# A change to a kernel

A Trainium2 kernel in raw Bass. Each change is traced through the code before it is run; then its result is given, and at the end why.

## The inputs

From the reference program:

~~~python
D_MODEL = 1024
BATCH = 1
SEQ = 512
DEPTH = 2
GRID_W = 64
CTX_LEN = 256
ATTN_HEADS = 4
ATTN_HEAD_DIM = 64
ATTN_V_DIM = 2 * ATTN_HEAD_DIM
ATTN_WIDTH = ATTN_HEADS * ATTN_V_DIM
QK_WIDTH = ATTN_HEADS * 2 * ATTN_HEAD_DIM
POOL_WINDOWS = (2, 4, 8, 16)
POOL_WIDTH = D_MODEL // 4
POOL_GROUP = POOL_WIDTH // len(POOL_WINDOWS)
CONV_WIDTH = D_MODEL // 4
CONV_KERNEL = 31
CONV_PAD = CONV_KERNEL // 2
MIX_WIDTH = ATTN_WIDTH + POOL_WIDTH + CONV_WIDTH
IN_WIDTH = 2 * QK_WIDTH + ATTN_WIDTH + POOL_WIDTH + 2 * CONV_WIDTH
SPLITS = (QK_WIDTH, 2 * QK_WIDTH, 2 * QK_WIDTH + ATTN_WIDTH,
          2 * QK_WIDTH + ATTN_WIDTH + POOL_WIDTH,
          2 * QK_WIDTH + ATTN_WIDTH + POOL_WIDTH + CONV_WIDTH)
FFN_HIDDEN = ((8 * D_MODEL + 3 * 256 - 1) // (3 * 256)) * 256
ROPE_THETA = 10000.0
EPS = 1e-6
BLOCK_Q = 128
DEPTH_2 = 1
V_HEAD_DIM = 128
QK_NOPE_DIM = 128
QK_ROPE_DIM = 64
Q_LORA_RANK = 256
KV_LORA_RANK = 256
MLA_HEADS = D_MODEL // (2 * V_HEAD_DIM)
def setup_inputs(seed=0):
    out = dict(first_inputs(seed))
    for name, value in second_inputs(seed + 1).items():
        if name != "x":
            out[name + "_2"] = value
    return out
def setup_inputs(seed=0):
    import zlib
    import numpy as np
    out = dict(_drawn_inputs(seed))
    spreads = {}
    factors = {'b_mod': 3.061,
     'norm1_g': 8.0,
     'q_norm_g': 8.0,
     'k_norm_g': 8.0,
     'lambda_q1': 6.71,
     'lambda_k1': 8.0,
     'lambda_q2': 27.064,
     'lambda_k2': 2.846,
     'subln_g': 46.277,
     'pool_scale': 8.0,
     'conv_dw_b': 64.0,
     'conv_ln_g': 64.0,
     'conv_ln_b': 64.0,
     'norm2_g': 6.446,
     'ctx_2': 6.376,
     'c_ctx_2': 2.701,
     'b_mod_2': 2.929,
     'g_norm_mix_2': 4.187,
     'g_norm_ffn_2': 16.298,
     'g_q_norm_2': 24.841,
     'w_uq_2': 3.503,
     'g_kv_norm_2': 24.499,
     'lb_fwd_2': 8.0,
     'lb_bwd_2': 8.0,
     'g_hgrn_norm_2': 44.445}
    for name, (base, spread) in spreads.items():
        noise = np.random.default_rng([zlib.crc32(name.encode()), seed]).standard_normal(out[name].shape)
        drawn = base * np.exp(spread * noise) if base else spread * noise
        out[name] = __import__('jax').numpy.asarray(drawn.astype(out[name].dtype))
    for name, factor in factors.items():
        out[name] = (out[name] * factor).astype(out[name].dtype)
    return out
~~~

## The kernel

This version passes the check below. Parts that the changes do not touch are left out, as marked.

~~~python
import math
from contextlib import ExitStack
import numpy as np
import concourse.bass as bass
from concourse import mybir
F32 = mybir.dt.float32
F32R = mybir.dt.float32r
I32 = mybir.dt.int32
ALU = mybir.AluOpType
ACT = mybir.ActivationFunctionType
AXX = mybir.AxisListType.X
P = 128
D = 1024
KD = D // P
LAT, CTX = 512, 256
TOK = LAT + CTX
# ... lines 17 to 22 left out
PAD = TAPS // 2
# ... lines 24 to 26 left out
POOL_LAT, POOL_CTX = WPAD, 3 * WPAD + LAT
CONV_W = PAD + LAT + PAD + CTX + PAD
CONV_LAT, CONV_CTX = PAD, 2 * PAD + LAT
HID = 2816
GROUPS = (6, 6, 6, 4)
MODN = 6 * D // 256
# ... lines 33 to 40 left out
C_ID, C_ONE, C_BLK, C_SWA, C_SWB, C_MF, C_MB, C_INVI, C_INVE, C_EPS, C_N = (
# ... lines 42 to 50 left out
    same = i[:, None] // CHUNK == i[None] // CHUNK
# ... lines 52 to 78 left out
def program(nc, a, out, layers=3):
    n_in = (10, 10, 14)
    base_in, base_out, base_ffn = [], [], []
# ... lines 82 to 89 left out
    parts = [[(0, LAT), (LAT, CTX)] if t == TOK else [(0, LAT)] for t in tok_all]
    units = []
    for l in range(3):
# ... lines 93 to 97 left out
        units.append(us)
    unit_base = [0, len(units[0]), len(units[0]) + len(units[1])]
    comps = (2, 2, 1)
# ... lines 101 to 120 stand in the diff
    w_out = [a["w_out"][0], a["w_out"][1], a["w_out_2"][0]]
    w_gate = [a["w_ffn_in"][0][:, 0:HID], a["w_ffn_in"][1][:, 0:HID], a["w_gate_2"][0]]
    w_up = [a["w_ffn_in"][0][:, HID:2 * HID], a["w_ffn_in"][1][:, HID:2 * HID], a["w_up_2"][0]]
# ... lines 124 to 138 left out
    def in_width(l, b):
        return sum(w for _, w in in_pieces(l, b))
    ctx = ExitStack()
    with ctx:
        def sb(name, shape, dt=F32, scope=ctx):
            return scope.enter_context(nc.sbuf_tensor(name, shape, dt))
        def sem(name):
            return ctx.enter_context(nc.semaphore(name))
        const = sb("const", [P, C_N])
        rot = sb("rot", [P, 2, TOK])
        col_a = sb("col_a", [P, A_ROWS])
        col_b = sb("col_b", [P, P])
        col_c = sb("col_c", [64, 8])
        cond = sb("cond", [P, 2, KD, 2])
        lam = sb("lam", [P, 2])
        lam_exp = sb("lam_exp", [P, 4])
        lam_prod = sb("lam_prod", [64, 4])
# ... lines 156 to 163 stand in the diff
        w_hi = sb("w_hi", [P, 2, 2048], F32R)
        w_lo = sb("w_lo", [P, 2, 2048], F32R)
        pool_wt = sb("pool_wt", [P, 2, P])
        mod_w = sb("mod_w", [P, 2, 2048])
# ... lines 168 to 177 left out
        h_hi = sb("h_hi", [P, KD, TOK], F32R)
# ... lines 179 to 194 left out
        h_lo = sb("h_lo", [P, KD, TOK], F32R)
# ... lines 196 to 210 left out
            v_nat = sb("v_nat", [P, TOK // P, 512], F32, s)
# ... lines 212 to 233 left out
        v_l = v_h
# ... lines 235 to 244 left out
        ps = ctx.enter_context(nc.psum_tensor("ps", [P, 4096], F32))
        ident = const[:, C_ID:C_ID + P]
        ones = const[:, C_ONE:C_ONE + P]
        eps = const[:, C_EPS:C_EPS + 1]
        const_in, vec_in, x_in_done, rot_in = sem("const_in"), sem("vec_in"), sem("x_in_done"), sem("rot_in")
        vec_t, cols_ready, cond_ready = sem("vec_t"), sem("cols_ready"), sem("cond_ready")
        lam_mul, lam_sum, lam_e = sem("lam_mul"), sem("lam_sum"), sem("lam_e")
# ... lines 252 to 258 stand in the diff
        n_sq, n_ss, n_std, n_xg, n_hi, n_h = (sem("n_sq"), sem("n_ss"), sem("n_std"), sem("n_xg"), sem("n_hi"),
                                              sem("n_h"))
        conv_sg = sem("conv_sg")
        p_sq, p_qg, p_ps, p_std, p_done = sem("p_sq"), sem("p_qg"), sem("p_ps"), sem("p_std"), sem("p_done")
        at_s, at_max, at_exp, at_a = sem("at_s"), sem("at_max"), sem("at_exp"), sem("at_a")
        at_t, at_copied, at_pv, at_saved = sem("at_t"), sem("at_copied"), sem("at_pv"), sem("at_saved")
        pad_ready, pool_ready = sem("pad_ready"), sem("pool_ready")
        m_sq, m_ss, m_std, m_o, m_hi, m_lo = (sem("m_sq"), sem("m_ss"), sem("m_std"), sem("m_o"), sem("m_hi"),
                                              sem("m_lo"))
# ... lines 268 to 280 left out
        uq_in, g_silu, m_f, ctx2_landed = sem("uq_in"), sem("g_silu"), sem("m_f"), sem("ctx2_landed")
        act_step, dve_step, pool_step = sem("act_step"), sem("dve_step"), sem("pool_step")
        o_t, o_copied, stored = sem("o_t"), sem("o_copied"), sem("stored")
        block = ctx.enter_context(nc.Block())
        def ffn_blocks(l):
            b, g0 = base_ffn[l], 0
            for g in GROUPS:
# ... lines 288 to 293 stand in the diff
        q_scale = 1.0 / math.sqrt(192)
        @block.sync
        def _(sp):
            sp.dma_start(const[:, :], a["const"]).then_inc(const_in, 16)
# ... lines 298 to 309 left out
            for name, r in (("q_norm_g", B_QG), ("k_norm_g", B_KG)):
                for half in range(2):
                    sp.dma_start(vec_b[r:r + 2, 64 * half:64 * half + 64], a[name]).then_inc(vec_in, 16)
            for i, name in enumerate(("lambda_q1", "lambda_k1", "lambda_q2", "lambda_k2")):
                sp.dma_start(vec_c[2 * i:2 * i + 2, :], a[name]).then_inc(vec_in, 16)
            sp.dma_start(x_in[:, 0:4, :], a["x"][0].rearrange("(t p) d -> p t d", p=P)).then_inc(x_in_done, 16)
            sp.dma_start(x_in[:, 4:6, :], a["ctx"][0].rearrange("(t p) d -> p t d", p=P)).then_inc(x_in_done, 16)
            def load_mod(m):
# ... lines 318 to 324 stand in the diff
                sp.dma_start(mod_bias[0:1, i % 2, :], b_mod[l][cols].rearrange("(o n) -> o n", o=1)
                             ).then_inc(mod_landed[i % 2], 16)
            def load_in(l, b):
                n = base_in[l] + b
                s = n % 2
                if n >= 2:
                    sp.wait_ge(lo_ready, n - 1)
                w = in_width(l, b)
                to = raw[:, s, 0:KD * w].rearrange("p (k n) -> p k n", n=w)
                pieces = in_pieces(l, b)
                at = 0
                for first, width in pieces:
                    src = w_in[l][:, first:first + width].rearrange("(k p) n -> p k n", p=P)
                    if len(pieces) == 2:
                        sp.dma_start(to[:, :, at:at + width], src).then_inc(w_landed[s], 16)
                    else:
                        sp.dma_start(to[:, 0:4, :], src[:, 0:4, :]).then_inc(w_landed[s], 16)
                        sp.dma_start(to[:, 4:8, :], src[:, 4:8, :]).then_inc(w_landed[s], 16)
                    at += width
            def load_cols(n, s, weights, cols, k):
                sp.wait_ge(lo_ready, n - 1)
                to = raw[:, s, 0:k * 256].rearrange("p (k n) -> p k n", n=256)
# ... lines 347 to 352 stand in the diff
            for l in range(layers):
# ... lines 354 to 361 stand in the diff
                    else:
                        sp.wait_ge(pw_ps, 2 * l)
                    for g in range(4):
                        half = 64 * (g % 2)
# ... lines 366 to 372 stand in the diff
                    for k in range(2):
                        src = a["w_uq_2"][0][k * P:(k + 1) * P, :].rearrange("p (h n) -> p h n", h=HEADS)
                        sp.dma_start(w_uq[:, k, 0:512].rearrange("p (h n) -> p h n", h=HEADS), src[:, :, 0:P]).then_inc(uq_in, 16)
                        sp.dma_start(w_uq[:, k, 512:768].rearrange("p (h n) -> p h n", h=HEADS), src[:, :, P:192]
                                     ).then_inc(uq_in, 16)
                        sp.dma_start(w_ukv[:, k, :], a["w_ukv_2"][0][k * P:(k + 1) * P, :]).then_inc(uq_in, 16)
# ... lines 379 to 384 stand in the diff
                            sp.wait_ge(lo_ready, i * 2 + (b_up + s - 1))
                            to = raw[:, s, :].rearrange("p (k n) -> p k n", n=256)
                            cols = bass.ds(i * 256 + (g0 + s) * P, P)
                            for half, weights in ((0, w_gate[l]), (128, w_up[l])):
# ... lines 389 to 394 stand in the diff
                                      bass.ds(i * 512 + 256 * s, 256), g)
            for t in range(4):
                sp.wait_ge(o_copied, 2 * t + 2)
                sp.dma_start(out[0, t * P:(t + 1) * P, :], y_out[:, t, :]).then_inc(stored, 16)
            sp.wait_ge(stored, 64)
# ... lines 400 to 406 stand in the diff
                if u >= 1:
                    pe.wait_ge(at_copied, unit_base[l] + u)
                for k in range(us[u]["nk"] // P):
                    ins = pe.transpose(ps[:, 2048 + P * k:2048 + P * k + P], probs[:, u % 2, 0, P * k:P * k + P], ident)
                ins.then_inc(at_t, 1)
            def times_v(u):
                if not us[u]["last"]:
                    return
                j, nk = pv_number(l, u), us[u]["nk"] // P
                pe.wait_ge(at_copied, unit_base[l] + u + 1)
                if j > pv_base[l]:
                    pe.wait_ge(at_saved, j)
                gw = us[u]["gw"]
                for k in range(nk):
                    ins = pe.matmul(ps[:, 3072:3072 + gw], values(us[u]["k0"] // P + k, us[u]["h"]), probs_t[:, k, 0:gw],
                                    start=(k == 0), stop=(k == nk - 1))
                ins.then_inc(at_pv, 1)
            for u, v in enumerate(us):
                for c in range(nc_):
                    if u >= 1:
                        pe.wait_ge(at_exp, comp_base[l] + nc_ * (u - 1) + c + 1)
                    pieces = [(0, 256)] if v["nk"] == CTX else [(0, 512), (512, 256)]
                    terms = scores(v, c)
                    for k0, kw in pieces:
                        for j, (q, keys) in enumerate(terms):
# ... lines 432 to 446 stand in the diff
        def attention_act(act, l, output):
            us, nc_ = units[l], comps[l]
# ... lines 449 to 470 left out
                    save(u - 2)
# ... lines 472 to 478 stand in the diff
                e0, sm = probs[:, u % 2, 0, 0:nk], small[:, u % 2, :]
                dve.wait_ge(at_exp, comp_base[l] + nc_ * (u + 1))
                link(dve.reciprocal(sm[:, 4:4 + nc_], sm[:, 2:2 + nc_]))
                if nc_ == 2:
                    e1 = probs[:, u % 2, 1, 0:nk]
                    link(dve.tensor_scalar(e1, e1, sm[:, 5:6], lam[:, l:l + 1], ALU.mult, ALU.mult))
                    ins = dve.scalar_tensor_tensor(e0, e0, sm[:, 4:5], e1, ALU.mult, ALU.subtract)
                else:
                    ins = dve.tensor_scalar(e0, e0, sm[:, 4:5], None, ALU.mult)
                ins.then_inc(at_a, 1)
            done = 0
            for u, v in enumerate(us):
                for c in range(nc_):
# ... lines 492 to 500 stand in the diff
                        background(j)
# ... lines 502 to 509 stand in the diff
        def block_floats(n):
            for l in range(3):
                if n < base_out[l]:
# ... lines 513 to 523 left out
        def spans(width):
            return [(0, LAT), (LAT, CTX)] if width == TOK else [(0, LAT)]
        ORDER = [list(range(NCH_LAT, NCH)) + list(range(NCH_LAT)),
                 list(range(NCH - 1, NCH_LAT - 1, -1)) + list(range(NCH_LAT - 1, -1, -1))]
        STATE = [5, 6, 7, 0, 1, 2, 3, 4, 5, 6, 7]
        def state_at(c):
            return 1024 * (c % 2) + P * (c // 2)
        def last_layer_pe(pe, products, products_nat, block_ready):
# ... lines 532 to 610 left out
            for h in range(HEADS):
# ... lines 612 to 615 left out
                for k in range(2):
                    for t0, tw in spans(TOK):
                        at = 1024 * h + t0
# ... lines 619 to 621 left out
            for t in range(TOK // P):
                pe.wait_ge(l_taken, 7 + t)
                for k in range(2):
                    cols = w_ukv[:, k, :].rearrange("p (h n) -> p h n", n=256)[:, :, P:256]
# ... lines 626 to 628 left out
            pe.wait_ge(l_taken, 16)
            def scores(u, c):
# ... lines 631 to 637 stand in the diff
                    pe.wait_ge(m_std, 8 + h - 1)
                pe.matmul(ps[:, 1024 * (h % 2):1024 * (h % 2) + LAT], ones, mix_sq[:, h % 2, :], start=True, stop=True
                          ).then_inc(m_ss, 1)
        def last_layer_act(act, next_hi, split_hi):
            act.wait_ge(lb_diff, 1)
            act.activation(lb[:, :, 0, :], lb[:, :, 1, :], ACT.Sigmoid).then_inc(lb_ready, 1)
            for b in range(14):
                n = base_in[2] + b
                next_hi(n)
                at = 2048 * (n % 2)
# ... lines 648 to 723 left out
        def last_layer_dve(dve, link):
# ... lines 725 to 749 left out
            for h in range(HEADS):
                for d in range(2):
# ... lines 752 to 781 left out
                    for j, c in enumerate(ORDER[d][:-1]):
# ... lines 783 to 786 left out
                        else:
                            frm = g_state[:, P * STATE[j - 1]:P * STATE[j - 1] + P]
# ... lines 789 to 804 left out
            dve.tensor_tensor(kpe[:, :], kpe[:, :], l_tmp[:, 0:TOK], ALU.add).then_inc(l_norm, 1)
            for j in range(2):
                dve.wait_ge(l_up, 7 + j)
                dve.wait_ge(l_norm, 4)
                link(dve.tensor_tensor(l_tmp[:, 0:LAT], ps[:, 2048 + 1024 * j:2048 + 1024 * j + LAT], rot[:, 1, 0:LAT], ALU.mult))
                link(dve.tensor_tensor(q_rope[:, j, :], q_rope[:, j, :], rot[:, 0, 0:LAT], ALU.mult))
# ... lines 811 to 817 stand in the diff
                                  ).then_inc(m_lo, 1)
            for h in range(HEADS):
                dve.wait_ge(m_std, 8 + h + 1)
                link(dve.reciprocal(mix_root[:, h % 2, :], mix_root[:, h % 2, :]))
                dve.scalar_tensor_tensor(hq[:, h, :], hq[:, h, :], col_a[:, A_GHN:A_GHN + 1], mix_root[:, h % 2, :],
                                         ALU.mult, ALU.mult).then_inc(m_o, 1)
# ... lines 824 to 833 left out
        def _(pool):
# ... lines 835 to 838 left out
            steps = [0]
            def link(ins):
# ... lines 841 to 846 stand in the diff
                    split_lo(base_in[l] + b, b, block_floats(base_in[l] + b))
                if l < 2:
                    if l == 0:
                        pool.wait_ge(xt_done, XT_STEPS)
                    else:
                        pool.wait_ge(gemm_done, base_in[l])
# ... lines 853 to 865 left out
                if l < 2:
# ... lines 867 to 870 left out
                    def add(to, frm, t, lo, hi, shift_a, shift_b):
# ... lines 872 to 895 left out
        def _(act):
# ... lines 897 to 930 left out
            for l in range(layers):
# ... lines 932 to 946 left out
                else:
                    for b in range(10):
                        n = base_in[l] + b
# ... lines 950 to 955 stand in the diff
                                                     ACT.Copy)
                            ins.then_inc(psum_free[n % 2], 1)
                        if b >= 8:
                            act.activation(conv_acc[:, b - 8, 0:T], ps[:, bank + 1024:bank + 1024 + T], ACT.Sigmoid
                                           ).then_inc(conv_sg, 1)
# ... lines 961 to 1048 left out
        def _(dve):
            steps = [0]
            def link(ins):
                steps[0] += 1
                ins.then_inc(dve_step, 1)
                dve.wait_ge(dve_step, steps[0])
            def mod_step(m, before):
# ... lines 1056 to 1062 stand in the diff
                                    ps[:, 3840:3844].rearrange("p (e c) -> p e c", c=2)).then_inc(mod_saved, 1)
                if m:
                    dve.tensor_copy(mod_row[:, mod_at[m] % 2, :], ps[0:2, 3584:3840]).then_inc(mod_copied, 1)
            def mod_list(ms):
                for m, before in zip(ms + [None], [None] + ms):
                    mod_step(m, before)
            def norm(ni, gain, mods_needed):
                T = norm_tokens(ni)
                l, which = ni // 2, ni % 2
                if ni < 6:
                    dve.wait_ge(mod_saved, mods_needed)
                    link(dve.scalar_tensor_tensor(gscale[:, :, :], modc[:, l % 2, 24 * which + 8:24 * which + 16, :], 1.0,
                                                  col_a[:, gain:gain + KD].unsqueeze(2).to_broadcast([P, KD, 2]),
                                                  ALU.add, ALU.mult))
                dve.wait_ge(n_std, ni + 1)
                link(dve.reciprocal(rstd[:, 0:T], rstd[:, 0:T]))
                def low(m):
                    dve.wait_ge(n_hi, KD * ni + m + 1)
                    for c, (t0, tw) in enumerate(spans(T)):
# ... lines 1082 to 1096 left out
                    if m >= 1:
                        low(m - 1)
# ... lines 1099 to 1104 stand in the diff
                    for c, (t0, tw) in enumerate(sp_):
                        xt = x[:, bass.ds(pair * 4 + (2 * s + t), 1), t0:t0 + tw].squeeze(1)
                        gate = modc_flat[:, bass.ds(pair * 8 + (96 * (l % 2) + 2 * (chunk + 2 * s + t) + c), 1)]
                        at = 2048 * s + 1024 * t + t0
                        ins = dve.scalar_tensor_tensor(xt, ps[:, at:at + tw], gate, xt, ALU.mult, ALU.add)
                ins.then_inc(psum_free[s], 1)
# ... lines 1111 to 1128 left out
            dve.wait_ge(lam_e, 1)
            for l in range(2):
# ... lines 1131 to 1136 stand in the diff
                    for s in range(4):
                        tt, half = s // 2, s % 2
# ... lines 1139 to 1141 left out
                                        ).then_inc(x_ready, 1)
                norm(2 * l, (A_N1, A_N1 + 8, A_GM)[l], (8, 48, 72)[l])
# ... lines 1144 to 1153 stand in the diff
                        elif b < 8:
                            dve.wait_ge(pad_ready, 2 * l + 2)
                            for t0, tw in parts[l]:
                                at = POOL_CTX if t0 else POOL_LAT
# ... lines 1158 to 1164 stand in the diff
                                                        conv_acc[:, b - 8, t0:t0 + tw], ALU.mult)
                        ins.then_inc(psum_free[n % 2], 1)
# ... lines 1167 to 1193 left out
                    width = CONV_W - 2 * PAD if l == 0 else LAT
                    def conv_tap(j):
                        k, t = j // 2, j % 2
                        w = col_b[:, 62 * l + 2 * k + t:62 * l + 2 * k + t + 1]
                        frm, acc = u_conv[:, t, k:k + width], conv_acc[:, t, 0:width]
# ... lines 1199 to 1201 left out
                        else:
                            dve.wait_ge(c_acc, 2 * TAPS * l + j - 1)
                            ins = dve.scalar_tensor_tensor(acc, frm, w, acc, ALU.mult, ALU.add)
# ... lines 1205 to 1211 stand in the diff
                            for t0, tw in parts[l]:
                                at = POOL_CTX if t0 else POOL_LAT
# ... lines 1214 to 1245 left out
                        ins.then_inc(c_yn, 1)
                    for t in range(2):
# ... lines 1248 to 1262 stand in the diff
                            tile = bass.ds(i * 2 + s, 1)
# ... lines 1264 to 1271 left out
        def _(pe):
            def mod_step(m, before):
                if before:
                    pe.wait_ge(mod_copied, mod_at[before] + 1)
                    for e in range(2):
                        ins = pe.matmul(ps[:, 3840 + 2 * e:3842 + 2 * e], mod_row[:, mod_at[before] % 2, P * e:P * e + P],
                                        ident[0:2, 0:2], start=True, stop=True)
                    if not m:
                        ins.then_inc(mod_cols, 1)
                if m:
                    l, j = m
                    i = mod_at[m]
                    if i and not before:
                        pe.wait_ge(mod_saved, i)
                    pe.wait_ge(mod_landed[i % 2], 32 * (i // 2 + 1))
                    for k in range(KD):
                        pe.matmul(ps[0:2, 3584:3840], cond[:, l // 2, k, :], mod_w[:, i % 2, 256 * k:256 * k + 256],
                                  start=(k == 0), stop=False)
                    pe.matmul(ps[0:2, 3584:3840], ones[0:1, 0:2], mod_bias[0:1, i % 2, :], start=False, stop=True
                              ).then_inc(mod_sum, 1)
# ... lines 1292 to 1294 left out
            def norm(ni, next_block):
                pe.wait_ge(psum_free[0], next_block // 2) if next_block else None
                T = norm_tokens(ni)
                for m in range(KD):
                    pe.wait_ge(n_sq, KD * ni + m + 1)
# ... lines 1300 to 1308 stand in the diff
                    m = cols.stop - cols.start
                    for k in range(k_tiles):
                        if t == 0 and k_ready:
                            k_ready(k)
                        for j, (w, v) in enumerate(((wh, hi), (wh, lo), (wl, hi))):
                            for t0, tw in sp_:
# ... lines 1315 to 1322 stand in the diff
                    for k in range(KD):
# ... lines 1324 to 1329 stand in the diff
                if used is not None:
                    pe.wait_ge(psum_free[s], used)
# ... lines 1332 to 1349 left out
            for l in range(layers):
# ... lines 1351 to 1364 left out
                else:
                    for b in range(10):
                        n = base_in[l] + b
# ... lines 1368 to 1376 stand in the diff
                        w = T if i < 4 else TOK
# ... lines 1378 to 1388 left out
                    pe.wait_ge(p_done, 8 * l + 8)
# ... lines 1390 to 1396 stand in the diff
                        return ins
                    for h in range(HEADS):
# ... lines 1399 to 1401 left out
                        over(ones, lambda t0, tw: qk[:, 4 + h % 2, t0:t0 + tw], 1024 * (h % 2)).then_inc(m_ss, 1)
# ... lines 1403 to 1416 left out
                    pe.wait_ge(m_lo, 8 * l + 5)
                    for t in range(2):
                        pe.wait_ge(c_sq, 2 * l + t + 1)
                        ins = over(ones, lambda t0, tw: qk[:, 4 + t, t0:t0 + tw], 2048, t == 0, t == 1)
# ... lines 1421 to 1440 stand in the diff
                            block_ready(n, s, i + b_down // 2)
                            products(s, g, 256, parts[l], hid_hi, hid_lo,
                                     (lambda k: pe.wait_ge(f_lo, f_base(l, g0) + k + 1)) if s == 0 else None)
# ... lines 1444 to 1448 left out
            for t in range(8):
                if t >= 2:
                    pe.wait_ge(o_copied, t - 1)
                for k in range(4):
                    at = 1024 + 512 * (t % 2) + P * k
# ... lines 1454 to 1476 left out
~~~

## The check

Each version is built for the chip and then run in the instruction-level simulator with its race detector on. The run must end, and the outputs must be finite and agree with the reference within bounds. A version can fail by a data race, a semaphore race, a deadlock, NaN or inf, wrong values, a read of memory that it has not written, or a refusal by the build. The simulator fills memory that was never written with NaN and refuses most reads of bytes that still belong to an earlier tile.

## Change 1, to the kernel above

~~~diff
--- before.py
+++ after.py
@@ -101,20 +101,29 @@
     comp_base = [0, 2 * unit_base[1], 2 * unit_base[2]]
     pv_base = [0, 8, 12]
     mods_first = [(0, j) for j in range(8)]
-    mods_in = [[(0, j) for j in range(8, MODN)] + [(1, j) for j in range(MODN)], [(2, j) for j in range(MODN)], []]
-    if layers == 1:
-        mods_in[0] = mods_in[0][:16]
-    if layers == 2:
-        mods_in[1] = []
-    mod_at = {}
-    for m in mods_first + mods_in[0] + mods_in[1]:
-        mod_at[m] = len(mod_at)
-    mod_lists = [ms[-1] for ms in [mods_first] + mods_in if ms]
-    def unit_mods(l, u):
-        steps = list(zip(mods_in[l] + [None], [None] + mods_in[l])) if mods_in[l] else []
-        k = len(units[l])
-        mine = steps[u * len(steps) // k:(u + 1) * len(steps) // k]
-        return mine[:1], mine[1:]
+    mods_with = {}
+    todo = [(0, j) for j in range(8, MODN)]
+    for b, k in ((1, 2), (2, 2), (3, 2), (4, 2), (5, 2), (6, 1), (7, 1), (8, 2), (9, 2)):
+        mods_with[base_in[0] + b], todo = todo[:k], todo[k:]
+    if layers > 1:
+        for b in range(4):
+            mods_with[base_out[0] + b] = [(1, 2 * b), (1, 2 * b + 1)]
+    todo = [(2, j) for j in range(8)] if layers > 2 else []
+    for b, k in ((1, 1), (2, 2), (3, 2), (4, 2), (5, 1)):
+        mods_with[base_in[1] + b], todo = todo[:k], todo[k:]
+    straight = [(n, m) for n, ms in sorted(mods_with.items()) for m in ms]
+    mod_order = mods_first + [m for n, m in straight if n < base_ffn[0]]
+    mod_order += [(1, j) for j in range(8, MODN)] if layers > 1 else []
+    mod_order += [m for n, m in straight if n >= base_ffn[0]]
+    mod_order += [(2, j) for j in range(8, MODN)] if layers > 2 else []
+    mod_at = {m: i for i, m in enumerate(mod_order)}
+    def mod_both(m):
+        return m[0] == 0 or m[1] < 8
+    mod_block = {m: n for n, m in straight}
+    mod_ops = [0]
+    for m in mod_order:
+        mod_ops.append(mod_ops[-1] + (0 if m in mods_first else 2 * KD if mod_both(m) else KD))
+    FFN_MODS = {0: 8, GROUPS[0]: 8 + GROUPS[0], HID // P - GROUPS[3]: MODN - GROUPS[3]}
     w_mod = [a["w_mod"][0], a["w_mod"][1], a["w_mod_2"][0]]
     b_mod = [a["b_mod"][0], a["b_mod"][1], a["b_mod_2"][0]]
     w_in = [a["w_in"][0], a["w_in"][1], a["w_in_2"][0]]
@@ -156,8 +165,9 @@
         gsub = sb("gsub", [P, 2])
         modc = sb("modc", [P, 2, 48, 2])
         gscale = sb("gscale", [P, KD, 2])
-        mod_row = sb("mod_row", [2, 2, 256])
-        mod_bias = sb("mod_bias", [1, 2, 256])
+        mod_bias = sb("mod_bias", [P, 2, 256])
+        mod_ctx = sb("mod_ctx", [P, 2, 256])
+        mod_row = mod_ctx[0:2, :, :]
         small = sb("small", [P, 2, 8])
         x = sb("x", [P, KD, TOK])
         raw = sb("raw", [P, 2, 2048])
@@ -252,7 +262,7 @@
         xt_done, x_ready = sem("xt_done"), sem("x_ready")
         mod_landed = [sem("mod_landed0"), sem("mod_landed1")]
         mod_sum, mod_copied, mod_cols = sem("mod_sum"), sem("mod_copied"), sem("mod_cols")
-        mod_saved, gs_ready = sem("mod_saved"), sem("gs_ready")
+        mod_saved, mod_mul, bias_clear = sem("mod_saved"), sem("mod_mul"), sem("bias_clear")
         w_landed = [sem("w_landed0"), sem("w_landed1")]
         hi_ready, lo_ready, gemm_done = sem("hi_ready"), sem("lo_ready"), sem("gemm_done")
         psum_free = [sem("psum_free0"), sem("psum_free1")]
@@ -288,6 +298,20 @@
                 yield b, b + g, g0, g
                 b += g + 4
                 g0 += g
+        def ffn_mods(l, g0):
+            return l + 1 < layers and g0 in FFN_MODS
+        def mod_part(ring, part, both):
+            if part and both:
+                return mod_ctx[:, ring, :]
+            return mod_w[:, ring, 1024 * part:1024 * part + 256]
+        MOD_AT = 1792
+        def mod_save(copy, n):
+            ms = mods_with.get(n, [])
+            if ms:
+                l, j = ms[0]
+                at = 2048 * (n % 2) + MOD_AT
+                copy(modc[:, l % 2, 2 * j:2 * (j + len(ms)), :],
+                     ps[:, at:at + 4 * len(ms)].rearrange("p (e c) -> p e c", c=2)).then_inc(mod_saved, len(ms))
         def f_base(l, g0):
             return l * (HID // P) + g0
         ED = 2 * HEADS
@@ -318,7 +342,13 @@
                 l, j = m
                 i = mod_at[m]
                 if i >= 2:
-                    sp.wait_ge(mod_sum, i - 1)
+                    before = mod_order[i - 2]
+                    if before in mods_first:
+                        sp.wait_ge(mod_sum, i - 1)
+                    elif before in mod_block:
+                        sp.wait_ge(gemm_done, mod_block[before] + 1)
+                    else:
+                        sp.wait_ge(gemm_done, base_in[before[0]])
                 cols = slice(256 * j, 256 * j + 256)
                 sp.dma_start(mod_w[:, i % 2, :].rearrange("p (k n) -> p k n", n=256),
                              w_mod[l][:, cols].rearrange("(k p) n -> p k n", p=P)).then_inc(mod_landed[i % 2], 16)
@@ -347,6 +377,7 @@
                 src = weights[:, cols].rearrange("(k p) n -> p k n", p=P)
                 sp.dma_start(to[:, 0:k // 2, :], src[:, 0:k // 2, :]).then_inc(w_landed[s], 16)
                 sp.dma_start(to[:, k // 2:k, :], src[:, k // 2:k, :]).then_inc(w_landed[s], 16)
+            sp.wait_ge(bias_clear, 1)
             for m in mods_first:
                 load_mod(m)
             sp.dma_start(rot[:, :, :], a["rot_a"]).then_inc(rot_in, 16)
@@ -354,8 +385,11 @@
                 if l == 2:
                     sp.wait_ge(gemm_done, base_in[2])
                     sp.dma_start(ctx2_in[:, :, :], a["ctx_2"][0].rearrange("(t p) d -> p t d", p=P)).then_inc(ctx2_landed, 16)
-                for b in range(n_in[l]):
-                    load_in(l, b)
+                for b in range(n_in[l] + 1):
+                    if b < n_in[l]:
+                        load_in(l, b)
+                    for m in mods_with.get(base_in[l] + b - 1, []):
+                        load_mod(m)
                 if l < 2:
                     if l == 0:
                         sp.wait_ge(pad_ready, 1)
@@ -366,7 +400,7 @@
                         sp.dma_start(pool_wt[half:half + 64, g // 2, half:half + 64], a["pool_w"][l][g]).then_inc(pw_in, 16)
                 for b in range(2):
                     load_cols(base_out[l] + b, b, w_out[l], slice(256 * b, 256 * b + 256), KD)
-                for m in mods_in[l]:
+                for m in mods_with.get(base_out[l], []):
                     load_mod(m)
                 if l == 2:
                     sp.wait_ge(g_o, ED)
@@ -379,6 +413,9 @@
                     sp.dma_start(rot[:, :, :], a["rot_b"]).then_inc(rot_in, 16)
                 for b in range(2, 4):
                     load_cols(base_out[l] + b, b % 2, w_out[l], slice(256 * b, 256 * b + 256), KD)
+                for b in range(1, 4):
+                    for m in mods_with.get(base_out[l] + b, []):
+                        load_mod(m)
                 for b_up, b_down, g0, g in ffn_blocks(l):
                     with sp.Fori(0, g // 2) as i:
                         for s in range(2):
@@ -389,6 +426,15 @@
                                 sp.dma_start(to[:, :, half:half + 128],
                                              weights[:, cols].rearrange("(k p) n -> p k n", p=P)
                                              ).then_inc(w_landed[s], 16)
+                            if ffn_mods(l, g0):
+                                j = FFN_MODS[g0]
+                                sp.wait_ge(gemm_done, i * 2 + (b_up + s - 1))
+                                cols = bass.ds(i * 512 + 256 * (j + s), 256)
+                                sp.dma_start(mod_w[:, s, :].rearrange("p (k n) -> p k n", n=256),
+                                             w_mod[l + 1][:, cols].rearrange("(k p) n -> p k n", p=P)
+                                             ).then_inc(mod_landed[s], 16)
+                                sp.dma_start(mod_bias[0:1, s, :], b_mod[l + 1][cols].rearrange("(o n) -> o n", o=1)
+                                             ).then_inc(mod_landed[s], 16)
                     with sp.Fori(0, 2) as i:
                         for s in range(2):
                             load_cols(i * 2 + (b_down + s), s, w_down[l][g0 * P:(g0 + g) * P, :],
@@ -400,7 +446,7 @@
         mix_f = v_nat[:, 0:3, :].rearrange("p a b -> p (a b)").rearrange("p (s t) -> p s t", t=TOK)
         def pv_number(l, u):
             return pv_base[l] + sum(v["last"] for v in units[l][:u])
-        def attention_pe(pe, l, scores, values, mod_step):
+        def attention_pe(pe, l, scores, values):
             us, nc_ = units[l], comps[l]
             def turn(u):
                 pe.wait_ge(at_a, unit_base[l] + u + 1)
@@ -432,15 +478,10 @@
                             ins = pe.matmul(ps[:, 1024 * c + k0:1024 * c + k0 + kw], q, keys(v["k0"] + k0, kw),
                                             start=(j == 0), stop=(j == len(terms) - 1))
                     ins.then_inc(at_s, 1)
-                early, late = unit_mods(l, u)
-                for m, before in early:
-                    mod_step(m, before)
                 if u >= 2:
                     times_v(u - 2)
                 if u >= 1:
                     turn(u - 1)
-                for m, before in late:
-                    mod_step(m, before)
             times_v(len(us) - 2)
             turn(len(us) - 1)
             times_v(len(us) - 1)
@@ -472,7 +513,7 @@
             save(len(us) - 2)
             copy_turned(len(us) - 1)
             save(len(us) - 1)
-        def attention_dve(dve, l, link, mod_step, background):
+        def attention_dve(dve, l, link, background):
             us, nc_ = units[l], comps[l]
             def combine(u):
                 nk = us[u]["nk"]
@@ -492,9 +533,6 @@
                     dve.wait_ge(at_s, comp_base[l] + nc_ * u + c + 1)
                     dve.tensor_reduce(small[:, u % 2, c:c + 1], ps[:, 1024 * c:1024 * c + v["nk"]], AXX, ALU.max, negate=True
                                       ).then_inc(at_max, 1)
-                early, late = unit_mods(l, u)
-                for m, before in early:
-                    mod_step(m, before)
                 if background:
                     upto = (u + 1) * 2 * TAPS // len(us)
                     for j in range(done, upto):
@@ -502,8 +540,6 @@
                     done = upto
                 if u >= 1:
                     combine(u - 1)
-                for m, before in late:
-                    mod_step(m, before)
             combine(len(us) - 1)
         vec_dmas = 14 + 3 + 2 + 1 + 4 + 4
         XT_STEPS = 12
@@ -631,7 +667,7 @@
                 half = slice(64 * (u["h"] % 2), 64 * (u["h"] % 2) + 64)
                 return [(q_nope[:, u["h"], u["q"]:u["q"] + P], lambda k0, kw: k_nope[:, u["h"], k0:k0 + kw]),
                         (q_rope[half, u["h"] // 2, u["q"]:u["q"] + P], lambda k0, kw: kpe[half, k0:k0 + kw])]
-            attention_pe(pe, 2, scores, lambda kt, h: v_l[:, kt, h * P:h * P + P], None)
+            attention_pe(pe, 2, scores, lambda kt, h: v_l[:, kt, h * P:h * P + P])
             for h in range(HEADS):
                 pe.wait_ge(m_sq, 8 + h + 1)
                 if h >= 2:
@@ -811,7 +847,7 @@
                 ins = dve.tensor_tensor(q_rope[:, j, :], q_rope[:, j, :], l_tmp[:, 0:LAT], ALU.add)
                 ins.then_inc(l_turned, 1)
                 dve.wait_ge(l_turned, j + 1)
-            attention_dve(dve, 2, link, None, None)
+            attention_dve(dve, 2, link, None)
             for h in range(HEADS):
                 dve.wait_ge(m_hi, 16 + h + 1)
                 dve.tensor_tensor(h_lo[:, h, 0:LAT], o_mla[:, h, :], h_hi[:, h, 0:LAT].bitcast(F32), ALU.subtract
@@ -841,6 +877,7 @@
                 steps[0] += 1
                 ins.then_inc(pool_step, 1)
                 pool.wait_ge(pool_step, steps[0])
+            pool.memset(mod_bias[:, :, :], 0.0).then_inc(bias_clear, 1)
             pool.memset(pool_wt[:, :, :], 0.0).then_inc(pad_ready, 1)
             for l in range(layers):
                 for b in range(2):
@@ -950,6 +987,7 @@
                         next_hi(n)
                         bank = 2048 * (n % 2)
                         if b < 4:
+                            mod_save(lambda to, frm: act.activation(to, frm, ACT.Copy), n)
                             w = T if b < 2 else TOK
                             for t in range(2):
                                 ins = act.activation(qk[:, 2 * b + t, 0:w], ps[:, bank + 1024 * t:bank + 1024 * t + w],
@@ -1056,7 +1094,7 @@
                 if m:
                     dve.wait_ge(mod_sum, mod_at[m] + 1)
                 else:
-                    dve.wait_ge(mod_cols, mod_lists.index(before) + 1)
+                    dve.wait_ge(mod_cols, 1)
                 if before:
                     l, j = before
                     dve.tensor_copy(modc[:, l % 2, 2 * j:2 * j + 2, :],
@@ -1099,6 +1137,30 @@
                 if ni < 6:
                     low(KD - 1)
             modc_flat = modc[:, :, :, :].rearrange("p a b c -> p (a b c)")
+            modc_lat = modc[:, :, :, 0:1].rearrange("p a b c -> p (a b) c")
+            def mod_multiply(layer, both, ring, landed, base):
+                dve.wait_ge(mod_landed[ring], landed)
+                for step in range(2 * KD if both else KD):
+                    part = 1 - step % 2 if both else step % 2
+                    tile = step // 2 if both else KD // 2 * part + step // 2
+                    c = part if both else 0
+                    w, to = mod_w[:, ring, 256 * tile:256 * tile + 256], mod_part(ring, part, both)
+                    by = cond[:, layer // 2, tile, c:c + 1]
+                    if step >= 2:
+                        dve.wait_ge(mod_mul, base + (step - 1))
+                    elif step == 1 and both:
+                        dve.wait_ge(mod_mul, base + 1)
+                    if step >= 2:
+                        ins = dve.scalar_tensor_tensor(to, w, by, to, ALU.mult, ALU.add)
+                    elif both or step == 0:
+                        ins = dve.scalar_tensor_tensor(to, w, by, mod_bias[:, ring, :], ALU.mult, ALU.add)
+                    else:
+                        ins = dve.tensor_scalar(to, w, by, None, ALU.mult)
+                    ins.then_inc(mod_mul, 1)
+            def mods_multiply(n):
+                for m in mods_with.get(n, []):
+                    i = mod_at[m]
+                    mod_multiply(m[0], mod_both(m), i % 2, 32 * (i // 2 + 1), mod_ops[i])
             def add_to_x(pair, n0, s, l, chunk, sp_):
                 dve.wait_ge(gemm_done, pair * 2 + (n0 + 1))
                 for t in range(2):
@@ -1131,6 +1193,7 @@
                 link(dve.scalar_tensor_tensor(lam[:, l:l + 1], lam_exp[:, l:l + 1], LAMBDA_INIT[l],
                                               lam_exp[:, 2 + l:3 + l], ALU.add, ALU.subtract))
             mod_list(mods_first)
+            dve.wait_ge(cond_ready, 4)
             for l in range(layers):
                 T = tok_all[l]
                 if l == 2:
@@ -1144,10 +1207,16 @@
                 if l == 2:
                     last_layer_dve(dve, link)
                 else:
-                    for b in range(4, 10):
+                    for b in range(10):
                         n = base_in[l] + b
                         bank = 2048 * (n % 2)
+                        mods_multiply(n)
+                        if b < 4:
+                            continue
                         dve.wait_ge(gemm_done, n + 1)
+                        if b >= 8:
+                            dve.wait_ge(conv_sg, 2 * l + b - 7)
+                        mod_save(dve.tensor_copy, n)
                         if b < 6:
                             ins = dve.tensor_copy(v_nat[:, :, 256 * (b - 4):256 * (b - 3)],
                                                   ps[:, bank:bank + 1536].rearrange("p (t n) -> p t n", n=256))
@@ -1158,7 +1227,6 @@
                                 ins = dve.tensor_copy(u_pool[:, b - 6, at:at + tw], ps[:, bank + t0:bank + t0 + tw])
                         else:
                             dve.wait_ge(pad_ready, 2 * l + 3)
-                            dve.wait_ge(conv_sg, 2 * l + b - 7)
                             for t0, tw in parts[l]:
                                 at = CONV_CTX if t0 else CONV_LAT
                                 ins = dve.tensor_tensor(u_conv[:, b - 8, at:at + tw], ps[:, bank + t0:bank + t0 + tw],
@@ -1205,7 +1273,8 @@
                         ins.then_inc(c_acc, 1)
                     for s in range(2):
                         dve.wait_ge(psum_free[s], base_out[l] // 2)
-                    attention_dve(dve, l, link, mod_step, conv_tap)
+                    attention_dve(dve, l, link, conv_tap)
+                    mods_multiply(base_out[l])
                     dve.wait_ge(pool_ready, l + 1)
                     for t in range(2):
                         for win, rows in ((win_s, slice(0, 64)), (win_t, slice(64, 128))):
@@ -1248,15 +1317,27 @@
                         dve.wait_ge(m_hi, 8 * l + 7 + t)
                         dve.tensor_tensor(h_lo[:, 6 + t, 0:T], mix_f[:, t, 0:T], h_hi[:, 6 + t, 0:T].bitcast(F32),
                                           ALU.subtract).then_inc(m_lo, 1)
-                with dve.Fori(0, 2) as i:
-                    for s in range(2):
-                        add_to_x(i, base_out[l] + s, s, l, 16, parts[l])
+                for b in range(4):
+                    if b >= 1:
+                        mods_multiply(base_out[l] + b)
+                    dve.wait_ge(gemm_done, base_out[l] + b + 1)
+                    mod_save(dve.tensor_copy, base_out[l] + b)
+                    add_to_x(b // 2, base_out[l] + b % 2, b % 2, l, 16, parts[l])
                 norm(2 * l + 1, (A_N2, A_N2 + 8, A_GF)[l], (24, 48, 72)[l])
                 for b_up, b_down, g0, g in ffn_blocks(l):
                     with dve.Fori(0, g // 2) as i:
                         for s in range(2):
                             f = i * 2 + (f_base(l, g0) + s)
+                            if ffn_mods(l, g0):
+                                j = FFN_MODS[g0]
+                                m = mod_at[l + 1, j]
+                                mod_multiply(l + 1, False, s, i * 32 + 32 * (m // 2 + 1),
+                                             i * (2 * KD) + (mod_ops[m] + s * KD))
                             dve.wait_ge(f_silu, f + 1)
+                            if ffn_mods(l, g0):
+                                dve.tensor_copy(modc_lat[:, bass.ds(i * 4 + (48 * ((l + 1) % 2) + 2 * (j + s)), 2), :],
+                                                ps[:, 2048 * s + MOD_AT:2048 * s + MOD_AT + 2].unsqueeze(2)
+                                                ).then_inc(mod_saved, 1)
                             dve.tensor_tensor(ffn_h[:, s, 0:T], ffn_sg[:, s, 0:T], ps[:, 2048 * s + 1024:2048 * s + 1024 + T],
                                               ALU.mult).then_inc(psum_free[s], 1)
                             dve.wait_ge(f_hi, f + 1)
@@ -1300,9 +1381,27 @@
                     for t0, tw in spans(T):
                         ins = pe.matmul(ps[:, t0:t0 + tw], ones, sq[:, m % 2, t0:t0 + tw], start=(m == 0), stop=(m == KD - 1))
                     ins.then_inc(n_ss, 1)
+            def mod_part_sum(s, k, ring, both):
+                at = 2048 * s + MOD_AT + 4 * k
+                for e in range(2):
+                    for part in range(2):
+                        to = at + 2 * e + part if both else at + e
+                        ins = pe.matmul(ps[:, to:to + 1], mod_part(ring, part, both)[:, P * e:P * e + P], ones[:, 0:1],
+                                        start=(both or part == 0), stop=(both or part == 1))
+                return ins
+            def mods_sum(n):
+                ms = mods_with.get(n, [])
+                if not ms:
+                    return None
+                def run():
+                    for k, m in enumerate(ms):
+                        pe.wait_ge(mod_mul, mod_ops[mod_at[m] + 1])
+                        ins = mod_part_sum(n % 2, k, mod_at[m] % 2, mod_both(m))
+                    return ins
+                return run
             def views(s, k, w):
                 return [t[:, s, 0:k * w].rearrange("p (k n) -> p k n", n=w) for t in (w_hi, w_lo)]
-            def products(s, k_tiles, width, sp_, hi, lo, k_ready=None):
+            def products(s, k_tiles, width, sp_, hi, lo, k_ready=None, then=None):
                 wh, wl = views(s, k_tiles, width)
                 for t in range((width + P - 1) // P):
                     cols = slice(t * P, min(width, t * P + P))
@@ -1315,8 +1414,10 @@
                                 at = 2048 * s + 1024 * t + t0
                                 ins = pe.matmul(ps[0:m, at:at + tw], w[:, k, cols], v[:, k, t0:t0 + tw],
                                                 start=(k == 0 and j == 0), stop=(k == k_tiles - 1 and j == 2))
+                if then:
+                    ins = then()
                 ins.then_inc(gemm_done, 1)
-            def products_nat(s, width, tiles):
+            def products_nat(s, width, tiles, then=None):
                 wh, wl = views(s, KD, width)
                 for t in range(tiles):
                     rows = slice(t * P, t * P + P)
@@ -1324,6 +1425,8 @@
                         for j, (w, v) in enumerate(((wh, h_hi), (wh, h_lo), (wl, h_hi))):
                             ins = pe.matmul(ps[:, 2048 * s + width * t:2048 * s + width * (t + 1)], v[:, k, rows],
                                             w[:, k, :], start=(k == 0 and j == 0), stop=(k == KD - 1 and j == 2))
+                if then:
+                    ins = then()
                 ins.then_inc(gemm_done, 1)
             def block_ready(n, s, used):
                 pe.wait_ge(lo_ready, n + 1)
@@ -1368,9 +1471,10 @@
                         block_ready(n, n % 2, n // 2 if n >= 2 else None)
                         kr = (lambda k: pe.wait_ge(n_h, KD * 2 * l + k + 1)) if b == 0 else None
                         if 4 <= b < 6:
-                            products_nat(n % 2, 256, TOK // P)
+                            products_nat(n % 2, 256, TOK // P, mods_sum(n))
                         else:
-                            products(n % 2, KD, in_width(l, b), spans(TOK if b in (2, 3) else T), h_hi, h_lo, kr)
+                            products(n % 2, KD, in_width(l, b), spans(TOK if b in (2, 3) else T), h_hi, h_lo, kr,
+                                     mods_sum(n))
                     for s in range(2):
                         pe.wait_ge(psum_free[s], base_out[l] // 2)
                     for i in range(8):
@@ -1390,7 +1494,7 @@
                     def scores(u, c):
                         return [(qk[64 * c:64 * c + 64, u["h"], u["q"]:u["q"] + P],
                                  lambda k0, kw: qk[64 * c:64 * c + 64, 4 + u["h"], k0:k0 + kw])]
-                    attention_pe(pe, l, scores, lambda kt, h: v_nat[:, kt, h * P:h * P + P], mod_step)
+                    attention_pe(pe, l, scores, lambda kt, h: v_nat[:, kt, h * P:h * P + P])
                     def over(lhs, src, at, first=True, last=True):
                         for t0, tw in parts[l]:
                             ins = pe.matmul(ps[:, at + t0:at + t0 + tw], lhs, src(t0, tw), start=first, stop=last)
@@ -1421,20 +1525,26 @@
                     ins.then_inc(c_ss, 1)
                     pe.wait_ge(m_lo, 8 * l + 6)
                     pe.wait_ge(c_yc, 2 * l + 2)
-                with pe.Fori(0, 2) as i:
-                    for s in range(2):
-                        n = i * 2 + (base_out[l] + s)
-                        block_ready(n, s, i + base_out[l] // 2)
-                        products(s, KD, 256, parts[l], h_hi, h_lo,
-                                 (lambda k: pe.wait_ge(m_lo, 8 * l + k + 1)) if s == 0 else None)
+                for b in range(4):
+                    n = base_out[l] + b
+                    block_ready(n, n % 2, n // 2)
+                    products(n % 2, KD, 256, parts[l], h_hi, h_lo,
+                             (lambda k: pe.wait_ge(m_lo, 8 * l + k + 1)) if b == 0 else None, mods_sum(n))
                 norm(2 * l + 1, base_ffn[l])
                 for b_up, b_down, g0, g in ffn_blocks(l):
+                    def mods_at(i, s):
+                        def run():
+                            m = mod_at[l + 1, FFN_MODS[g0]]
+                            pe.wait_ge(mod_mul, i * (2 * KD) + (mod_ops[m] + (s + 1) * KD))
+                            return mod_part_sum(s, 0, s, False)
+                        return run
                     with pe.Fori(0, g // 2) as i:
                         for s in range(2):
                             n = i * 2 + (b_up + s)
                             block_ready(n, s, i + b_up // 2)
                             products(s, KD, 256, parts[l], h_hi, h_lo,
-                                     (lambda k: pe.wait_ge(n_h, KD * (2 * l + 1) + k + 1)) if s == 0 else None)
+                                     (lambda k: pe.wait_ge(n_h, KD * (2 * l + 1) + k + 1)) if s == 0 else None,
+                                     mods_at(i, s) if ffn_mods(l, g0) else None)
                     with pe.Fori(0, 2) as i:
                         for s in range(2):
                             n = i * 2 + (b_down + s)
~~~

### Trace

Step 1. The hunks in order:
- Tables: `mods_with`, `mod_order`, `mod_at`, `mod_both`, `mod_ops` and `FFN_MODS` replace the attention-time modulation lists.
- SBUF: `mod_bias` grows to [P,2,256], `mod_ctx` is new, and `mod_row` becomes a view of it.
- Semaphores: `mod_mul` and `bias_clear` are added, `gs_ready` goes.
- Helpers: `mod_part`, `MOD_AT`=1792 and `mod_save`.
- SP: `load_mod` waits change; loads move beside the in blocks, the out blocks and the FFN up blocks.
- Attention on PE and DVE loses `mod_step`.
- Pool clears `mod_bias`.
- ACT saves modulation columns for b<4.
- DVE: `mod_multiply`, saves, `conv_sg` wait moved up, out loop unrolled, FFN mods added.
- PE: `mod_part_sum`, `mods_sum` and `then` hooks; out loop unrolled.

Step 2. Index tables. MODN = 6*1024/256 = 24. Layer 0 in blocks carry 2+2+2+2+2+1+1+2+2 = 16 entries, (0,8)..(0,23), at 8..23. Out blocks 0..3 carry (1,0)..(1,7) at 24..31. (1,8)..(1,23) take 32..47, (2,0)..(2,7) take 48..55, and (2,8)..(2,23) take 56..71. `FFN_MODS` is {0:8, 6:14, 18:20}, covering 6+6+4 = 16 columns. Every starting index (32, 38, 44, 56, 62, 68) is even, so ring s matches index parity. The tables are consistent.

Step 3. Multiply counts. `mod_ops[8]`=0, `mod_ops[24]`=256, `mod_ops[32]`=384. In the FFN, trip i and slot s start at 384+16i+8s, and PE waits for 384+16i+8(s+1). These agree. With `both`, step 0 reads tile 0 into `mod_ctx`; step 1 rewrites tile 0 in place after `base + 1`; step 2 reads `mod_ctx` after `base + 1`; step 3 waits `base + 2`. Without `both`, part 0 holds tiles 0..3 at 0 and part 1 tiles 4..7 at 1024. Bias sits on row 0 only, so the column sum with ones adds it once. `bias_clear` orders the clear before the loads. The arithmetic holds.

Step 4. PSUM. Does column 1792 collide with products? For t=1 a TOK block ends at 1024+512+256 = 1792, and `products_nat` ends at 1536. Modulation columns are 1792..1799. They share the fourth bank of the half, and their `start=True` clears its written-bits, but only after the block's own accumulation has been issued to its end on the same PE queue. Saves come before `psum_free`. For b>=8, ACT's sigmoid reads columns reaching that bank; the moved `dve.wait_ge(conv_sg, 2 * l + b - 7)` stands before `mod_save`. In the FFN the copy follows `f_silu`. No conflict appears.

Step 5. Does PE wait for ever in `mods_sum`? For block 11, DVE runs `mods_multiply` at b=1, after the `gemm_done` of block 10. The load of index 26 waits on `mod_block[(1,0)] + 1` = 11. Each wait points backward, so there is no cycle.

Step 6. Ring reuse by `load_mod`. Taking base_in[0]=0, base_out[0]=10, base_ffn[0]=14, index 28, (1,4), follows index 26, which belongs to block 11: the wait is `gemm_done` 12. Index 30, (1,6), follows (1,4) of block 12: the wait is 13. Index 31, (1,7), also waits 13. Both belong to block 13, `mods_with[base_out[0] + 3]`. PE's last read of their `mod_w` rings is signalled by `gemm_done` 14. These waits protect the rings properly.

Step 7. Is the first FFN load held until block 13 has finished? SP goes straight from those two loads to `ffn_blocks(0)`, with b_up=14, g0=0. At i=0, s=0 the new wait is `sp.wait_ge(gemm_done, i * 2 + (b_up + s - 1))` = 0+14+0-1 = 13. The earlier `lo_ready` wait is also 13. Value 13 means block 12 is done, and SP has already passed that value to load (1,6). Nothing new is waited for, since `lo_ready` 13 likewise speaks only of block 12's weights.

SP then issues `sp.dma_start(mod_w[:, s, :]...)` with s=0 for (1,8). Slot 0 is where (1,6), index 30, was just sent. Block 13's use of it is DVE `mods_multiply(base_out[0] + 3)`, reading and rewriting `mod_w[:, 0, :]`, followed by PE reading `mod_part(0, ...)`. Neither is covered by `gemm_done` 13. Even the (1,6) DMA need not have landed: the Trainium skill's DMA page says two DMAs on one queue are not ordered as to their writes and that only the completion semaphore orders them. SP waits on no `mod_landed`.

Step 8. Could another slot or trip hide this? At s=1 the wait is 14, so block 13 is finished and slot 1 is safe. At i=1, s=0 it is 15: block 14, the last user of slot 0, is done. The formula assumes slot s was last used two blocks earlier, which fails at the seam because block 13 uses both slots. Groups at g0=6 and g0=18 start after down blocks without mods. Layer 1's out blocks carry no mods either. The hole is the layer 0 seam, with `mod_bias[0:1, 0, :]` exposed the same way.

Step 9. A consequence on the semaphore: DVE waits `mod_landed[0]` >= 32*16 = 512 for index 30, and increments of index 32 can help meet that. This is the same missing order seen from the semaphore side.

Step 10. A later place: `mod_both` is false for (1,8)..(1,23), so their FFN save writes only c=0 through `modc_lat`. Yet `norm(3)` reads `modc[:, l % 2, 24 * which + 8:24 * which + 16, :]`, slot 1, columns 32..39, both c. No printed line writes c=1 there. That is a read of never-written bytes, though it comes in layer 1, well after the seam. The unprinted lines could only matter by a clear of `modc`.

Step 11. Weighing. The overwrite of `mod_w` slot 0 by the (1,8) load is unordered on every schedule and comes in layer 0. The semaphore reading of it is second, and the unwritten `modc` columns come later. The forecast is a data race on `mod_w`/`mod_bias` slot 0 at the passage from out blocks to the FFN of layer 0.

Verdict before the run: it fails with a data race (chance of passing: 6 in 100).

### Result

The version failed with a data race.

~~~text
RaceCondition: Single-core race (core 0)
WRITE(mod_w) without proper synchronization with prior op WRITE(mod_w) that updates mod_landed0 to 496, but this WRITE only waited on mod_landed0 >= 480. Both are SDMA packets (numbered per (queue, engine) ring, over the whole run, in the order their producers registered them): prior is packets on HWDGE queue of SP (qSPDynamicHW) engines 0,1,2,3,4,5,6,7,8,9,10,11,12,13,14,15 (#124 on engine 0); current is packets on HWDGE queue of SP (qSPDynamicHW) engines 0,1,2,3,4,5,6,7,8,9,10,11,12,13,14,15 (#130 on engine 0): same ring (engine 0), but no packet from #124 up to (not including) #130 carries  [cut]
Prior Instruction I-219 :  SP DMACopy wait:S[gemm_done]>=13 out=[dt.float32@mod_w_set:[[4096, 128], [256, 8], [1, 256]]] in=[dt.float32@in_w_mod_set+6292992:[[6144, 128], [786432, 8], [1, 256]]] queue=qSPDynamicHW mode=Copy oob_is_err=True cce_op=AluOpType.bypass single_packet=False ant_dge_precooked=True  update:S[mod_landed0]+=16
Current Instruction I-251 :  SP DMACopy out=[dt.float32@mod_w_set:[[4096, 128], [256, 8], [1, 256]], R64[SP_bcreg0_lo:SP_bcreg0_hi]] in=[dt.float32@in_w_mod_set:R[SP_tmp_249][[6144, 128], [786432, 8], [1, 256]], R64[SP_bcreg0_lo:SP_bcreg0_hi]] queue=qSPDynamicHW mode=Copy oob_is_err=True cce_op=AluOpType.bypass single_packet=False ant_dge_precooked=True  update:S[mod_landed0]+=16
~~~

## Trying a fix

Step 7 found it: I-219 is index 30's load, raising `mod_landed0` from 480 to 496; I-251 is index 32's. SP must first see `gemm_done` 14; one wait before `sp.Fori` covers both rings. Step 10's unwritten `modc` columns are kept out of `norm(3)` too.

~~~diff
--- before.py
+++ after.py
@@ -418,4 +418,6 @@
                         load_mod(m)
                 for b_up, b_down, g0, g in ffn_blocks(l):
+                    if g0 == 0 and ffn_mods(l, g0):
+                        sp.wait_ge(gemm_done, b_up)
                     with sp.Fori(0, g // 2) as i:
                         for s in range(2):
@@ -1110,6 +1112,8 @@
                 if ni < 6:
                     dve.wait_ge(mod_saved, mods_needed)
-                    link(dve.scalar_tensor_tensor(gscale[:, :, :], modc[:, l % 2, 24 * which + 8:24 * which + 16, :], 1.0,
-                                                  col_a[:, gain:gain + KD].unsqueeze(2).to_broadcast([P, KD, 2]),
+                    nc_g = len(spans(T))
+                    link(dve.scalar_tensor_tensor(gscale[:, :, 0:nc_g],
+                                                  modc[:, l % 2, 24 * which + 8:24 * which + 16, 0:nc_g], 1.0,
+                                                  col_a[:, gain:gain + KD].unsqueeze(2).to_broadcast([P, KD, nc_g]),
                                                   ALU.add, ALU.mult))
                 dve.wait_ge(n_std, ni + 1)
~~~

`gemm_done` 14 follows block 13's PE sums, which follow its multiplies and the landing of both its loads, so slot 0 is free. Everything block 13 needs is already issued, so no cycle arises. The narrower `gscale` write assumes that the left-out lines of `norm` use one column per span, which is likely. A later ordering fault in the FFN loops or the reuse of `mod_w` in layer 2 could still show. Chance of passing: 70 in 100.

The patched version passed the check.

The run confirms the patched version as a whole, though not on a chip; neither hunk was tested alone. The wait cures the race. It also holds back the first `w_gate` and `w_up` loads and stands in layer 1, where the out blocks load no modulation weights; a wait of `i * 2 + (b_up + s)` at the modulation load would be another place, which was not run. The `gscale` hunk rests on left-out lines: it guesses that `norm_tokens(3)` is LAT and that `norm` uses one column of `gscale` per span.

## Why change 1 failed

The deciding rule is from the Trainium skill's DMA page: DMAs on one queue are not ordered as to their writes, and the order comes from the completion semaphore. SP may wait on it directly or through a chain of waits that includes it, as `gemm_done` 14 does. Before the change every modulation load went through `load_mod` with `sp.wait_ge(mod_sum, i - 1)` from index 2 on, and the FFN loop loaded none. A chip could be harmed, because `(1, 8)` can overwrite weights that block 13 still multiplies, and its increments can help fill the count that DVE waits for.

The trace in hindsight. Step 7 decided it, and step 9's reading of the semaphore holds as well.

The second fault, step 10, was not reached by the failing run. Its arithmetic stands: columns 32..39 of `modc` for layer 1 are saved with c=0 alone. The patched version reads only `0:nc_g`, with `nc_g = len(spans(T))`. That removes the unwritten read if `norm_tokens(3)` is LAT; that definition is left out. If so, and if `norm` uses one column of `gscale` per span, no value that the kernel uses came from the unwritten columns, and the hunk only avoids an unused read. No run shows a failure from it, since the version with only the wait was not run.

To carry over. When a ring's loads pass from straight code into a loop whose wait assumes that each slot was last used two blocks earlier, compute the first trip's wait for each slot against the block that really last used it, here block 13 using both slots.
